# A change to a kernel

A Trainium2 kernel in raw Bass. Each change is traced through the code before it is run; then its result is given, and at the end why.

## The inputs

From the reference program:

~~~python
D_MODEL = 1024
BATCH = 1
SEQ = 128
DEPTH = 2
DEC_BATCH = 1
DEC_SEQ = 512
PAST_LEN = 128
GRID_W = 64
ROPE_THETA = 10000.0
EPS = 1e-6
Q_BLOCK = 128
N_BRANCH = 4
BRANCH_W = D_MODEL // 4
GDN_HEADS = 4
GDN_DK = BRANCH_W // GDN_HEADS
GDN_DV = BRANCH_W // GDN_HEADS
GDN_CHUNK = 64
CONV_K = 5
DIFF_HEADS = 4
DIFF_DV = BRANCH_W // DIFF_HEADS
DIFF_DQK = DIFF_DV // 2
SGU_GROUPS = 4
SGU_DIM = BRANCH_W // SGU_GROUPS
SPATIAL_CHUNK = 128
GQA_HEADS = 4
GQA_KV_HEADS = 2
GQA_DH = BRANCH_W // GQA_HEADS
N_GROUPS = 4
EXPERTS_PER_GROUP = 4
N_EXPERTS = N_GROUPS * EXPERTS_PER_GROUP
TOP_K_INNER = 2
D_EXPERT = D_MODEL // 4
IN_COLS = sum(IN_WIDTHS)
kernel_name = 'hybrid_diffusion_prefix_trunk'
~~~

The reference program's inputs, by name, type and shape:

~~~text
x_prompt: float32 [1, 128, 1024]
x_sample: float32 [1, 512, 1024]
state_gdn: float32 [1, 2, 2, 4, 64, 64]
cache_diff_k: float32 [1, 2, 128, 4, 64]
cache_diff_v: float32 [1, 2, 128, 4, 64]
cache_gqa_k: float32 [1, 2, 128, 2, 64]
cache_gqa_v: float32 [1, 2, 128, 2, 64]
c: float32 [1, 1024]
c_ctx: float32 [1024]
ada_w: float32 [2, 1024, 6144]
ada_b: float32 [2, 6144]
norm1: float32 [2, 1024]
norm2: float32 [2, 1024]
w_in: float32 [2, 1024, 6928]
gdn_conv: float32 [2, 5, 768]
gdn_a_log: float32 [2, 2, 4]
gdn_dt_bias: float32 [2, 2, 4]
gdn_norm: float32 [2, 64]
diff_lambda: float32 [2, 4, 32]
diff_norm: float32 [2, 64]
sgu_norm: float32 [2, 256]
sgu_ws: float32 [2, 4, 128, 128]
sgu_b: float32 [2, 4, 128]
gqa_qnorm: float32 [2, 64]
gqa_knorm: float32 [2, 64]
w_branch: float32 [2, 4, 256, 1024]
w_out: float32 [2, 1024, 1024]
moe_wg: float32 [2, 1024, 4]
moe_bg: float32 [2, 4]
moe_we: float32 [2, 1024, 16]
moe_be: float32 [2, 16]
moe_w1: float32 [2, 16, 1024, 256]
moe_w3: float32 [2, 16, 1024, 256]
moe_w2: float32 [2, 16, 256, 1024]
final_norm: float32 [1024]
~~~

## The kernel

This version passes the check below. Parts that the changes do not touch are left out, as marked.

~~~python
import math
from contextlib import ExitStack
import numpy as np
import concourse.bass as bass
from concourse import mybir
F32 = mybir.dt.float32
I32 = mybir.dt.int32
ALU = mybir.AluOpType
ACT = mybir.ActivationFunctionType
AX = mybir.AxisListType
P = 128
D = 1024
KD = D // P
# ... lines 14 to 16 left out
NT = T // P
EPS = 1e-6
GRID_W = 64
H = 4
DK = 64
NQKV = 6
CONV = 5
CONV_IN = CTX + LAT + 4 * (CONV // 2)
CONV_OUT = CONV_IN - 2 * (CONV // 2)
QKV_COLS = NQKV * P
TOK_COLS = 2064
GATE_COL = QKV_COLS + TOK_COLS
C_GATE, C_AB, C_QB, C_KB, C_VB, C_U, C_V, C_QD, C_KD, C_VD = 0, 256, 272, 528, 784, 1040, 1296, 1552, 1808, 1936
NE, NG, EPG, FE = 16, 4, 4, 256
HS = 64
HU = 36
MT = HU // 2
NS = 6
VISITS = HU // NS
# ... lines 36 to 42 stand in the diff
    i = np.arange(P)
    lower = (i[:, None] >= i[None, :])
    upper = (i[:, None] <= i[None, :])
    parts, at, where = [], 0, {}
    def put(name, a):
        nonlocal at
        a = np.asarray(a, np.float32).reshape(P, -1)
        where[name] = (at, a.shape[1])
        at += a.shape[1]
        parts.append(a)
    put("ident", np.eye(P))
    put("ones", np.ones((P, P)))
    put("blockones", (i[:, None] // DK) == (i[None, :] // DK))
    put("tri0", upper)
    put("tri1", lower)
    put("neg0", np.where(upper, 0, MASKED))
    put("neg1", np.where(lower, 0, MASKED))
    put("before", i[:, None] < i[None, :])
    masks = []
    for s in LEVELS:
        pair = (i[:, None] // (2 * s)) == (i[None, :] // (2 * s))
# ... lines 64 to 69 stand in the diff
        nf = d // 4
        inv = (np.float32(10000.0) ** (-np.arange(nf, dtype=np.float32) / np.float32(nf))).astype(np.float32)
        ar, ac = row[:, None] * inv[None, :], col[:, None] * inv[None, :]
        c = np.concatenate([np.cos(ar), np.cos(ar), np.cos(ac), np.cos(ac)], 1)
        s = np.concatenate([-np.sin(ar), np.sin(ar), -np.sin(ac), np.sin(ac)], 1)
        put("cos_" + name, c.reshape(NT - 1, P, d).transpose(1, 0, 2))
        put("sin_" + name, s.reshape(NT - 1, P, d).transpose(1, 0, 2))
    put("first", np.tile(4.0 - np.arange(4), (P, 1)))
    put("tile_no", np.tile(np.arange(HU), (P, 1)))
    put("steps", np.tile(HS * np.arange(MAXT), (P, 1)))
# ... lines 80 to 87 left out
MODB = XT + KD * T
PTOK = MODB + 4 * D
MERGED = PTOK
OT = PTOK + NT * D
QPRE = PTOK + NT * TOK_COLS
OALL = QPRE + NQKV * CONV_IN
RING = OALL + NT * D
# ... lines 95 to 97 left out
class Own:
    def __init__(self, eng, sem):
        self.eng, self.sem, self.n = eng, sem, {}
    def tell(self, ins, sem):
        self.n[sem.name] = self.n.get(sem.name, 0) + 1
        ins.then_inc(sem, 1)
        self.eng.wait_ge(sem, self.n[sem.name])
    def link(self, ins):
        self.tell(ins, self.sem)
    def send(self, ins, sem):
        self.n[sem.name] = self.n.get(sem.name, 0) + 1
        ins.then_inc(sem, 1)
    def settle(self, sem):
        self.eng.wait_ge(sem, self.n[sem.name])
def build(nc, a, outs, where):
    ctx = ExitStack()
    ds = bass.ds
    with ctx:
# ... lines 116 to 128 left out
        psum = ctx.enter_context(nc.psum_tensor("psum", [P, 8, 512], F32))
# ... lines 130 to 135 left out
        def c_(name):
            at, w = where[name]
            return consts[:, at:at + w]
        def ar(at, *shape):
            n = int(np.prod(shape))
            v = arena[:, at:at + n]
            if len(shape) == 2:
                v = v.rearrange("p (a b) -> p a b", b=shape[1])
            elif len(shape) == 3:
                v = v.rearrange("p (a b c) -> p a b c", b=shape[1], c=shape[2])
            return v
# ... lines 147 to 154 left out
        def bank(i, n=1):
            return psum[:, i:i + n, :].rearrange("p a b -> p (a b)")
        ident, ones = c_("ident"), c_("ones")
# ... lines 158 to 166 left out
        Q = {n: ctx.enter_context(nc.semaphore(n)) for n in "scat g0 g1 f0 f1 f2 f3 wa0 wa1 wa2 wa3 wa4 wa5 wb0 wb1 wb2 wb3 wb4 wb5".split()}
# ... lines 168 to 176 left out
        def bc(v, shape, axis):
            return v.unsqueeze(axis).broadcast_to([P, *shape])
# ... lines 179 to 182 left out
        rows = ar(PTOK + NT * D, 6, 256)
# ... lines 184 to 195 left out
        def load_ada_half(sp, S, layer, n):
# ... lines 197 to 199 left out
            src = a["ada_w"][ds(layer, 1), kh * 512:(kh + 1) * 512, i * D:(i + 1) * D]
            sp.dma_start(ada_ring[n % 3], src.rearrange("a (k p) n -> p (a k) n", p=P)).then_inc(S[f"aw{n % 3}"], 16)
# ... lines 202 to 211 left out
        def ada_row(own, S, i, where_of):
            b, c0 = where_of(i)
            add = nc.vector.tensor_tensor(rows[:, i, :], psum[:, b, c0:c0 + 256], ada_b[:, i, :], ALU.add)
# ... lines 215 to 220 left out
        def store_ada(sp, S, layer):
            sp.wait_ge(S["row_done"], 6)
            for c in range(4):
                for st in range(2):
                    sp.dma_start(mod_rows[ds(layer, 1), st, :].rearrange("a (i c j) -> c a i j", i=6, c=4)[c],
                                 rows[CT * c + st:CT * c + st + 1, :, :]).then_inc(S["stored_mod"], 16)
# ... lines 227 to 276 left out
                act.dma_start(h[:, 1:NT, :], a["x_sample"][0].rearrange("(t p) d -> p t d", p=P)).then_inc(S0["loaded"], 16)
                act.dma_start(consts[:, :], a["consts"]).then_inc(S0["loaded"], 16)
                act.dma_start(ids[:, :], a["ids"]).then_inc(S0["loaded"], 16)
                act.wait_ge(S0["loaded"], 64)
# ... lines 281 to 287 stand in the diff
                        "vss")
        M = sems("merge", "lg0 lg1 lg2 h_in wo g1 wa0 wa1 own_a own_v own_p tr_ps tr_done sig up_ps prod sum "
                          "out_ps gprod")
        R = sems("route", "modb own_a own_v std xm xt_ps xt_done w_in lg_ps e_in e_out e2_in e2_out assign "
                          "rank_ps slots stored aw0 aw1 aw2 rows_in mod_ps row_done stored_mod")
        X = sems("exp", "f1 ids_in own_v st0 st1 xt_ps xt_done h_ps sig hdn "
                        "ht_ps ht_done y_ps y_v g2 fused")
        def modulate_tiles(eng_v, own, S, tmp, A_, B_, want=None):
            for t in range(NT):
# ... lines 297 to 301 left out
                own.tell(nc.vector.tensor_tensor(tmp[:, t % 2, :], tmp[:, t % 2, :], B_[:, st, :], ALU.add), S["xm"])
        GW = 256
# ... lines 304 to 310 left out
        def load_gate_weights(sp, sem, chunk):
            at = GATE_COL + chunk * GW
# ... lines 313 to 330 left out
        def gate_filler(pe, S, bank_of):
            issued = [0]
            def fill(n):
                for _ in range(min(n, GITEMS * KD - issued[0])):
                    i, k = issued[0] // KD, issued[0] % KD
                    c, part = i // PER_CHUNK, i % PER_CHUNK
                    if k == 0:
                        if part == 0 and c >= 2:
                            pe.wait_ge(S[f"gw{c % 2}"], 16 * (c // 2))
                        before = [j for j in range(i) if bank_of(j) == bank_of(i)]
                        if before:
                            pe.wait_ge(S["gl_done"], before[-1] + 1)
                    f, half = (part // 2) * P, (part % 2) * HT
                    ins = nc.tensor.matmul(psum[:, bank_of(i), 0:HT], gw[c % 2][:, k, f:f + P],
                                           gate_xt[:, k, half:half + HT], start=(k == 0), stop=(k == KD - 1))
                    if k == KD - 1:
                        ins.then_inc(S["gl_ps"], 1)
                    issued[0] += 1
            return fill
        def gate_evacuator(act, own, S, bank_of):
            copied = [0]
            def evac(n):
                n = min(n, GITEMS)
                for i in range(copied[0], n):
                    act.wait_ge(S["gl_ps"], i + 1)
                    if i >= 3:
                        act.wait_ge(S[f"gs{i % 3}"], 16 * (i // 3))
                    own.send(nc.scalar.activation(gout[:, i % 3, :], psum[:, bank_of(i), 0:HT], ACT.Copy), S["gl_done"])
                copied[0] = max(copied[0], n)
# ... lines 360 to 371 left out
        def load_modb(sp, sem, scale, shift):
            for j, (st, at) in enumerate(((0, scale), (1, scale), (0, shift), (1, shift))):
                sp.dma_start(modb[:, j, :], row_of(l, st, at * D)).then_inc(sem, 16)
        with nc.Block() as block:
# ... lines 376 to 402 left out
            def evacuate(i, copy):
                n, kind, x0, x1, x2 = items[i]
                src = psum[:, 4 + i % 4, :]
# ... lines 406 to 411 left out
            def _(pe):
# ... lines 413 to 420 left out
                def project(i):
                    n, kind, x0, x1, x2 = items[i]
# ... lines 423 to 459 left out
            def _(v):
# ... lines 461 to 468 left out
                for i in range(1, len(items), 2):
                    v.wait_ge(N1["proj_ps"], i + 1)
                    own.send(evacuate(i, lambda o, x: nc.vector.tensor_copy(o, x)), N1["evac_v"])
        qkv = ar(MODB, NQKV, CONV_OUT)
        o_all = ar(OALL, NT, D)
        g0 = RING
        kvtok = ar(g0, NT, 512)
        dtm = ar(g0 + 2560, 2, H, P)
        mm_ = ar(g0 + 3584, 2, H, P)
# ... lines 478 to 485 stand in the diff
        S_ = ar(g0 + 11264, 4, P)
        sig = ar(TMP, 2, CONV_OUT)
        convw = ar(TMP + 1300, CONV, NQKV)
# ... lines 489 to 494 left out
        gcols = sm(300, NT, 16)
        gbk = sm(380, NT, 16)
# ... lines 497 to 501 left out
        def pos(t):
            return 0 if t == 0 else 2 * (CONV // 2) + t * P
        def tiles_of(step):
# ... lines 505 to 518 stand in the diff
                clear(sp, "norm1")
                for k in range(CONV):
                    sp.dma_start(convw[:, k, :], a["gdn_conv"][ds(l, 1), k, :].rearrange("a (c p) -> p (a c)", p=P),
                                 allow_slow_non_contiguous=True).then_inc(G["conv_in"], 16)
                for dst, src in ((dtb, a["gdn_dt_bias"][ds(l, 1)].rearrange("a d h -> (a d h)")),
                                 (alog, a["gdn_a_log"][ds(l, 1)].rearrange("a d h -> (a d h)")),
                                 (gng, a["gdn_norm"][ds(l, 1)].rearrange("a d -> (a d)"))):
                    sp.dma_start(dst, src.partition_broadcast(P)).then_inc(G["tiny_in"], 16)
                move_gates(sp, G, 0, range(16))
                sp.wait_ge(G["s_new"], 8)
                for hf in range(2):
                    for d in range(2):
                        blocks = S_[hf * DK:(hf + 1) * DK, 2 * d:2 * d + 2, hf * DK:(hf + 1) * DK]
                        sp.dma_start(outs["state"][0, ds(l, 1), d, hf::2].rearrange("a c k v -> k (a c) v"), blocks)\
                          .then_inc(G["s_out"], 16)
                sp.wait_ge(G["s_out"], 64)
                for hf in range(2):
                    for d in range(2):
                        blocks = S_[hf * DK:(hf + 1) * DK, 2 * d:2 * d + 2, hf * DK:(hf + 1) * DK]
                        sp.dma_start(blocks, a["state_gdn"][0, ds(l, 1), d, hf::2].rearrange("a c k v -> k (a c) v"))\
                          .then_inc(G["s_in"], 16)
                sp.wait_ge(G["s_in"], 64)
# ... lines 541 to 543 left out
            def _(pe):
                fill = gate_filler(pe, G, gdn_gate_bank)
# ... lines 546 to 557 left out
                for t in range(NT):
                    if t >= 2:
                        pe.wait_ge(G["tr_done"], t - 1)
                    for c in range(4):
                        ins = nc.tensor.transpose(psum[:, 4 + t % 2, c * P:(c + 1) * P],
                                                  qkv[:, 2 + c, pos(t):pos(t) + P], ident)
                    ins.then_inc(G["tr_ps"], 1)
                    if t in (1, 3):
                        fill(KD)
                pe.wait_ge(G["la"], 1)
                for t in range(NT):
                    for d in range(2):
                        nc.tensor.matmul(psum[:, 0, t * 16 + 4 * d:t * 16 + 4 * d + 4], c_(f"tri{d}"),
                                         la[:, t, 4 * d:4 * d + 4], start=True, stop=True)
                    ins = nc.tensor.matmul(psum[:, 0, t * 16 + 8:t * 16 + 16], ones, la[:, t, :], start=True, stop=True)
# ... lines 573 to 579 stand in the diff
                            o = slice(hh * P, (hh + 1) * P)
                            ins = nc.tensor.matmul(psum[:, 4 + d, o],
                                                   la[:, t, 4 * d + hh:4 * d + hh + 1].broadcast_to([P, P]),
# ... lines 583 to 590 stand in the diff
                            pe.wait_ge(G["xt_new"], 2 * nl * step)
                        for d, t in enumerate(tiles):
                            for hh in range(H):
                                base, c = (hh % 2) * DK, hh // 2
                                kt = qkv[base:base + DK, 2 + c, pos(t):pos(t) + P]
                                other = qkv[base:base + DK, col + c, pos(t):pos(t) + P]
                                ins = nc.tensor.matmul(psum[:, first + hh % 2, (2 * d + c) * P:(2 * d + c + 1) * P],
# ... lines 598 to 625 stand in the diff
                                    nc.tensor.matmul(psum[:, 2 + d, o:o + DK], Xt[:, d, hh, :],
                                                     half(T_[:, d, hh, :], s, d), start=True, stop=True)
                                o += 256
                                ins = nc.tensor.matmul(psum[:, 2 + d, o:o + DK], T_[:, d, hh, :],
                                                       half(Xt[:, d, hh, :], s, 1 - d), start=True, stop=True)
                            ins.then_inc(G["u_ps"], 1)
                        fill(FILL_U)
                    pe.wait_ge(G["zero"], 1)
                    if step == 1:
                        pe.wait_ge(G["s_in"], 64)
                    for d, t in enumerate(tiles):
                        pe.wait_ge(G["xt_new"], (step * nl + nl - 1) * 2 + d + 1)
                        for c in range(2):
                            nc.tensor.matmul(psum[:, d, c * P:(c + 1) * P], qkv[:, 2 + c, pos(t):pos(t) + P],
# ... lines 640 to 643 left out
                        ins.then_inc(G["ksqs_ps"], 1)
                    fill(FILL_S)
                    for d, t in enumerate(tiles):
                        pe.wait_ge(G["r_new"], 2 * step + d + 1)
# ... lines 648 to 650 left out
                        ins.then_inc(G["y_ps"], 1)
                    fill(FILL_Y)
                    for d, t in enumerate(tiles):
                        pe.wait_ge(G["y_done"], 2 * step + d + 1)
                        pe.wait_ge(G["kd"], 2 * step + d + 1)
                        if step < NT - 1:
                            pe.wait_ge(G["gsub"], H * (2 * step + d + 3))
# ... lines 658 to 660 left out
                        ins.then_inc(G["st_ps"], 1)
# ... lines 662 to 664 left out
                        ins.then_inc(G["my_ps"], 1)
                fill(GITEMS * KD)
            @block.scalar
            def _(act):
                own = Own(act, G["own_a"])
                evac = gate_evacuator(act, own, G, gdn_gate_bank)
# ... lines 671 to 678 left out
                for c in range(4):
# ... lines 680 to 682 left out
                    own.tell(nc.scalar.activation(sig[:, c % 2, :], qkv[:, c, :], ACT.Square), G["sq"])
# ... lines 684 to 687 left out
                    evac(9 + c)
                act.wait_ge(G["ab_abs"], 1)
                own.link(nc.scalar.activation(abe, abx, ACT.Exp))
                own.tell(nc.scalar.activation(abe, abe, ACT.Ln, bias=one_col), G["ab_exp"])
                for t in range(NT):
                    act.wait_ge(G["tr_ps"], t + 1)
                    own.tell(nc.scalar.activation(kvtok[:, t, :], psum[:, 4 + t % 2, :], ACT.Copy), G["tr_done"])
                    evac(13 + t // 2)
                act.wait_ge(G["gcols"], 1)
# ... lines 697 to 718 stand in the diff
                        own.send(nc.scalar.activation(y_[:, d, :], psum[:, 2 + d, 0:256], ACT.Copy), G["y_done"])
                    evac(FILL_PRE + FILL_STEP * (step + 1) // KD)
                evac(GITEMS)
                act.wait_ge(G["oreduced"], 1)
# ... lines 723 to 725 left out
            def _(v):
# ... lines 727 to 731 left out
                own.tell(vec.memset(o_all[:, :, 0:256], 0.0), G["zero"])
                for c in range(NQKV):
                    own.link(vec.tensor_scalar(qkv[:, c, :], qpre[:, c, 0:CONV_OUT], conv_w(c, 0), None, ALU.mult))
                    for k in range(1, CONV):
                        ins = vec.scalar_tensor_tensor(qkv[:, c, :], qpre[:, c, k:k + CONV_OUT], conv_w(c, k),
                                                       qkv[:, c, :], ALU.mult, ALU.add)
                        (own.link if k < CONV - 1 else lambda x: own.tell(x, G["conv"]))(ins)
                own.link(vec.tensor_copy(ab, ptok[:, :, C_AB:C_AB + 16]))
                own.link(vec.tensor_tensor(ab[:, :, 0:8], ab[:, :, 0:8], bc(dtb, [NT, 8], 1), ALU.add))
                own.tell(vec.scalar_tensor_tensor(abx, ab, -1.0, ab, ALU.mult, ALU.min), G["ab_abs"])
                v.wait_ge(G["sqrt"], 1)
                for c in range(4):
                    v.wait_ge(G["sqrt"], c + 1)
                    own.link(vec.reciprocal(sig[:, c % 2, :], sig[:, c % 2, :]))
                    own.tell(vec.tensor_tensor(qkv[:, c, :], qkv[:, c, :], sig[:, c % 2, :], ALU.mult), G["qkn"])
                v.wait_ge(G["ab_exp"], 1)
                own.link(vec.scalar_tensor_tensor(la, ab[:, :, 0:8], 0.0, abe[:, :, 0:8], ALU.max, ALU.add))
                own.link(vec.tensor_tensor(la, la, bc(alog, [NT, 8], 1), ALU.mult))
                own.tell(vec.tensor_scalar(la, la, -1.0, None, ALU.mult), G["la"])
                own.link(vec.scalar_tensor_tensor(abx[:, :, 8:16], ab[:, :, 8:16], 0.0, abe[:, :, 8:16],
                                                  ALU.min, ALU.subtract))
# ... lines 753 to 761 stand in the diff
                        for hh in range(H):
                            own.send(vec.scalar_tensor_tensor(
# ... lines 764 to 771 stand in the diff
                    v.wait_ge(G["kk_ps"], step + 1)
                    for d in range(2):
                        own.send(vec.tensor_tensor(heads(bt[:, d]), prod(0, d), heads(dtm[:, d]), ALU.mult), G["bt"])
# ... lines 775 to 793 stand in the diff
                                         G["x_new"])
                            x = halves(Xt[:, d], s, 1 - d)
                            own.send(vec.tensor_tensor(x, x, blocks(psum[:, 2 + d, 256:512], s), ALU.subtract),
                                     G["xt_new"])
                    hd = lambda x: x.rearrange("p (a b) -> p a b", a=H)
                    for d, t in enumerate(tiles):
                        v.wait_ge(G["ksqs_ps"], 2 * step + d + 1)
                        egb = bc(eg[:, t, 4 * d:4 * d + 4], [H, DK], 2)
                        own.link(vec.tensor_tensor(hd(r_[:, d, :]), hd(psum[:, d, 0:256]), egb, ALU.mult))
                        own.send(vec.tensor_tensor(r_[:, d, :], kvtok[:, t, 256:512], r_[:, d, :], ALU.subtract),
                                 G["r_new"])
                    for d, t in enumerate(tiles):
                        egb = bc(eg[:, t, 4 * d:4 * d + 4], [H, DK], 2)
                        own.link(vec.tensor_tensor(hd(oq[:, d, :]), hd(psum[:, d, 256:512]), egb, ALU.mult))
                    for d, t in enumerate(tiles):
                        v.wait_ge(G["st_ps"], 2 * step + d + 1)
                        if step == 1 and d == 0:
                            v.wait_ge(G["s_in"], 64)
                        for c in range(2):
                            for hf in range(2):
                                q = slice(hf * DK, (hf + 1) * DK)
                                hh = 8 + 4 * d + 2 * c + hf
# ... lines 816 to 819 left out
                    for d, t in enumerate(tiles):
                        v.wait_ge(G["my_ps"], 2 * step + d + 1)
# ... lines 822 to 825 left out
                v.wait_ge(G["osum"], 1)
                own.tell(vec.tensor_reduce(oss, otmp.rearrange("p t (h d) -> p (t h) d", h=H), AX.X, ALU.add),
                         G["oreduced"])
                v.wait_ge(G["ostd"], 1)
                own.link(vec.reciprocal(oss, oss))
                for t in range(NT):
                    own.link(vec.tensor_tensor(oA(t), oA(t), bc(oss[:, t * H:(t + 1) * H], [H, DK], 2), ALU.mult))
                    own.link(vec.tensor_tensor(oA(t), oA(t), bc(gng, [H, DK], 1), ALU.mult))
# ... lines 834 to 837 left out
            @block.gpsimd
            def _(g):
                own = Own(g, G["own_p"])
# ... lines 841 to 849 stand in the diff
                        if step:
                            g.wait_ge(G["st_ps"], 2 * (step - 1) + d + 1)
                        own.send(nc.gpsimd.tensor_tensor(
                            kd_[:, d, :].rearrange("p (a b) -> p a b", a=H),
                            kvtok[:, t, 0:256].rearrange("p (a b) -> p a b", a=H),
                            bc(ekd[:, t, 4 * d:4 * d + 4], [H, DK], 2), ALU.mult), G["kd"])
                    for s in range(nl):
                        for d in range(2):
                            if s == 0:
# ... lines 859 to 868 stand in the diff
        qk = ar(g0, 7, QK_COLS)
        vcb, vcd = ar(g0 + 5376, 256), ar(g0 + 5632, 128)
        kcb, kcd = ar(g0 + 5760, 256), ar(g0 + 6016, 128)
        E2 = [ar(g0 + 6144, 2, 640), ar(TMP, 2, 640)]
        PT = [ar(g0 + 7424, 5, P), ar(TMP + 1280, 5, P)]
        ws = ar(g0 + 8064, H, P)
        wsT = ar(g0 + 8576, H, P)
        vn = ar(g0 + 9088, NT, 256)
        qdn = ar(g0 + 10368, NT, 384)
        rt1 = ar(MODB, NT, 512)
        rt2 = ar(MODB + 2560, 512)
        cb, sb_ = (c_(f"{x}_b").rearrange("p (t d) -> p t d", d=32) for x in ("cos", "sin"))
        cd, sd = (c_(f"{x}_d").rearrange("p (t d) -> p t d", d=64) for x in ("cos", "sin"))
# ... lines 882 to 903 left out
        with nc.Block() as block:
            @block.sync
            def _(sp):
                clear(sp, "gdn")
                for dst, src in ((qg, a["gqa_qnorm"]), (kg, a["gqa_knorm"]), (dng, a["diff_norm"]), (sgn, a["sgu_norm"])):
                    sp.dma_start(dst, src[ds(l, 1)].rearrange("a d -> (a d)").partition_broadcast(P)).then_inc(B["in_b"], 16)
# ... lines 910 to 915 left out
                for dst, src in ((kcb, a["cache_diff_k"]), (vcb, a["cache_diff_v"]), (kcd, a["cache_gqa_k"]),
                                 (vcd, a["cache_gqa_v"])):
                    sp.dma_start(dst, src[0, ds(l, 1)].rearrange("a s h d -> (a s) (h d)")).then_inc(B["in_ws"], 16)
                for dst, src in ((outs["dk"], ptok[:, 0, C_KB:C_KB + 256]), (outs["dv"], ptok[:, 0, C_VB:C_VB + 256]),
                                 (outs["gv"], ptok[:, 0, C_VD:C_VD + 128])):
                    sp.dma_start(dst[0, ds(l, 1)].rearrange("a s h d -> (a s) (h d)"), src).then_inc(B["ctx_out"], 16)
# ... lines 922 to 929 left out
            def _(pe):
                tr = nc.tensor.transpose
                fill = gate_filler(pe, B, att_gate_bank)
# ... lines 933 to 966 left out
                def scores(i):
                    for n in units_of[i]:
# ... lines 969 to 971 left out
                        if j < H:
                            hh = 2 * j + u
                            chunk, kchunk, base, w = hh // 4, 4 + hh // 4, 32 * (hh % 4), 32
                        else:
                            g = j - H
                            chunk, kchunk, base, w = 2 + g % 2, 6, DK * (g // 2), DK
# ... lines 978 to 997 left out
                def values(i):
# ... lines 999 to 1001 left out
                    if i:
                        pe.wait_ge(B["o_done"], i)
# ... lines 1004 to 1027 left out
            def _(act):
                own = Own(act, B["own_a"])
                evac = gate_evacuator(act, own, B, att_gate_bank)
# ... lines 1031 to 1081 left out
            def _(v):
# ... lines 1083 to 1126 left out
                def combine(i):
# ... lines 1128 to 1130 left out
                    if i >= 2:
                        v.wait_ge(B["o_done"], i - 1)
# ... lines 1133 to 1141 left out
                def outputs(i):
                    t, j = att_items[i]
                    v.wait_ge(B["o_ps"], i + 1)
                    at = (256 + j * DK) if j < H else (768 + (j - H) * DK)
# ... lines 1146 to 1202 left out
        with nc.Block() as block:
            @block.sync
            def _(sp):
                clear(sp, "att")
                for i in range(2 * H):
# ... lines 1208 to 1214 left out
                    at = n * KD + c * 4
# ... lines 1216 to 1373 left out
                    nc.tensor.matmul(o, c_("before"), assign[:, t, :], start=(t == 0), stop=True)
# ... lines 1375 to 1509 left out
        with nc.Block() as block:
            @block.sync
            def _(sp):
# ... lines 1513 to 1519 left out
                sp.wait_ge(X["y_ps"], MT)
# ... lines 1521 to 1523 left out
            def _(g):
# ... lines 1525 to 1534 left out
                def load_down(u):
                    if u >= NS:
                        g.wait_ge(X["y_ps"], (u - NS) // 2 + 1)
# ... lines 1538 to 1571 left out
            def _(pe):
# ... lines 1573 to 1600 left out
                def down(j):
# ... lines 1602 to 1615 left out
                    ins.then_inc(X["y_ps"], 1)
# ... lines 1617 to 1627 left out
            def _(act):
                def evac_x(j):
# ... lines 1630 to 1632 left out
                    nc.scalar.activation(xgT[:, j % 2, :], bank(0, 2), ACT.Copy).then_inc(X["xt_done"], 1)
                evac_x(0)
                for j in range(MT + 1):
# ... lines 1636 to 1642 left out
                    if j < MT:
                        act.wait_ge(X["ht_ps"], j + 1)
                        if j >= 1:
                            act.wait_ge(X["y_ps"], j)
                        nc.scalar.activation(hT, psum[:, 2 + j % 2, 0:256], ACT.Copy)\
                            .then_inc(X["ht_done"], 1)
                    if j >= 1:
                        act.wait_ge(X["y_v"], j)
                        for hf in range(2):
                            at = unit_of(2 * (j - 1) + hf) * HS
                            act.dma_start(y_rows[at:at + HS, :], yv[hf * HS:(hf + 1) * HS, (j - 1) % 2, :])\
                               .then_inc(stX[(j - 1) % 2], 16)
                for t in range(NT):
                    f1 = fin[2 * (t % 4)]
                    act.wait_ge(fX[t % 4], 32 * (t // 4 + 1))
                    nc.scalar.activation(f1, f1, ACT.Copy, scale=wtop[:, t, 0:1]).then_inc(X["f1"], 1)
            @block.vector
            def _(v):
                vec = nc.vector
                def store_y(j):
                    v.wait_ge(X["y_ps"], j + 1)
# ... lines 1664 to 1687 left out
        F = sems("fin", "gain own_a own_v std done out")
# ... lines 1689 to 1691 left out
        with nc.Block() as block:
            @block.sync
            def _(sp):
                sp.dma_start(fgain, a["final_norm"].partition_broadcast(P)).then_inc(F["gain"], 16)
                for t in range(NT):
                    sp.wait_ge(F["done"], t + 1)
# ... lines 1698 to 1729 left out
    given.update(consts=table, layer_consts=layer, ids=ids)
# ... lines 1731 to 1737 left out
~~~

## The check

Each version is built for the chip and then run in the instruction-level simulator with its race detector on. The run must end, and the outputs must be finite and agree with the reference within bounds. A version can fail by a data race, a semaphore race, a deadlock, NaN or inf, wrong values, a read of memory that it has not written, or a refusal by the build. The simulator fills memory that was never written with NaN and refuses most reads of bytes that still belong to an earlier tile.

## Change 1, to the kernel above

~~~diff
--- before.py
+++ after.py
@@ -36,7 +36,9 @@
 PASSES = NS // 2
 MAXT = T // HS
 CT = 32
-LEVELS = [1, 2, 4, 8, 16, 32, 64]
+LEVELS = [16, 32, 64]
+BW = 16
+NB = P // BW
 MASKED = -1e30
 BIG = 1e30
 def constants():
@@ -64,6 +66,7 @@
         row_hi, col_hi = (i[:, None] // s) % 2, (i[None, :] // s) % 2
         masks += [pair & (row_hi == 0) & (col_hi == 1), pair & (row_hi == 1) & (col_hi == 0)]
     put("levels", np.stack(masks, 1))
+    put("diag", (i[:, None] // BW) == (i[None, :] // BW))
     tok = np.arange(LAT)
     row, col = (tok // GRID_W).astype(np.float32), (tok % GRID_W).astype(np.float32)
     for name, d in (("b", 32), ("d", 64)):
@@ -281,7 +284,7 @@
         N1 = sems("norm1", "h_out gate_w modb w0 w1 w2 own_a own_v std xm xt_ps xt_done proj_ps evac_a evac_v")
         G = sems("gdn", "gl_ps gl_done gw0 gw1 gs0 gs1 gs2 conv_in tiny_in own_a own_v own_p conv sig silu sq ssq sqrt qkn tr_ps tr_done ab_abs "
                         "ab_exp la gcol_ps gcols gexps g_ps kk_ps kq_ps gsub dt bt mm bs t_ps t_done u_ps x_new xt_new "
-                        "ksqs_ps r_new y_ps y_done my_ps o_done kd st_ps s_new s_in s_out zero osum oreduced "
+                        "xt0 x0_ps x0 g16_ps kk16_ps kk16 e16_in e16_out d16 lb_ps x16 picks ksqs_ps r_new y_ps y_done my_ps o_done kd st_ps s_new s_in s_out zero osum oreduced "
                         "ostd osig ofin")
         B = sems("att", "gl_ps gl_done gw0 gw1 gs0 gs1 gs2 in_b in_ws own_a own_v own_p sq rstd_in rstd qd_ready roped tr_ps tr_done ctx_out sc_ps "
                         "mx e comb rl pt_ps pt_done o_ps o_done wt_ps wt_done vn z_ps z_done lam_e lam ssd sstd "
@@ -478,8 +481,16 @@
         bt = ar(g0 + 4608, 2, H, P)
         bs = ar(g0 + 5632, 2, H, P)
         X_ = ar(g0 + 6656, 2, H, P)
-        Xt = ar(g0 + 7680, 2, H, P)
+        Xts = [ar(g0 + 7680, 2, H, P), ar(QPRE, 2, H, P)]
         T_ = ar(g0 + 8704, 2, H, P)
+        NTH = NT * H
+        D16 = ar(QPRE, BW, 2, NTH)
+        kk16 = ar(QPRE + 640, BW, NTH)
+        kkt = ar(QPRE + 960, H, P)
+        X16 = [ar(QPRE + 1472 + d * 320, BW, NTH) for d in range(2)]
+        xd = ar(QPRE + 2112, BW, NTH)
+        gg = ar(QPRE + 2432, 2, 2 * NTH)
+        eye16 = ar(QPRE + 2512, BW)
         r_ = ar(g0 + 9728, 2, 256)
         y_ = ar(g0 + 10240, 2, 256)
         kd_ = ar(g0 + 10752, 2, 256)
@@ -505,14 +516,31 @@
             return (0, 0) if step == 0 else (step, NT - step)
         conv_w = lambda c, k: convw[:, k, c:c + 1]
         gdn_gate_bank = lambda i: 6 + i % 2
-        FILL_PRE, FILL_KK, FILL_T, FILL_U, FILL_S, FILL_Y = 15, 3, 2, 1, 2, 2
-        FILL_STEP = FILL_KK + FILL_T + (len(LEVELS) - 1) * (FILL_T + FILL_U) + FILL_S + FILL_Y
+        FILL_PRE, FILL_KK, FILL_X, FILL_T, FILL_U, FILL_S, FILL_Y = 18, 4, 3, 2, 2, 2, 3
+        FILL_STEP = FILL_KK + FILL_X + len(LEVELS) * (FILL_T + FILL_U) + FILL_S + FILL_Y
         def half(x, s, which):
             return x.rearrange("p (b w c) -> p b w c", w=2, c=LEVELS[s])[:, :, which, :]
         def halves(x, s, which):
             return x.rearrange("p h (b w c) -> p h b w c", w=2, c=LEVELS[s])[:, :, :, which, :]
         def blocks(x, s):
             return x.rearrange("p (h b c) -> p h b c", h=H, c=LEVELS[s])
+        nl = len(LEVELS)
+        same_block = c_("diag")
+        picks = ar(g0 + 6656, BW, P)
+        row_of_block = lambda r: picks[:, r, :]
+        lb_at, used = {}, [0, 0, 0, 0, 0]
+        for q in range(BW - 1):
+            n = (BW - 1 - q) * NTH
+            b = next(b for b in (0, 1, 2, 3, 4) if used[b] + n <= 512 and (used[b] == 0 or used[b] + n <= 512))
+            lb_at[q] = (b, used[b])
+            used[b] += n
+        def lb(q):
+            b, at = lb_at[q]
+            n = BW - 1 - q
+            return psum[:, b, at:at + n * NTH].rearrange("p (i b) -> p i b", b=NTH)
+        def later(d, q):
+            r = q if d == 0 else BW - 1 - q
+            return r, (slice(r + 1, BW) if d == 0 else slice(0, r))
         with nc.Block() as block:
             @block.sync
             def _(sp):
@@ -573,7 +601,6 @@
                 ins.then_inc(G["gcol_ps"], 1)
                 pe.wait_ge(G["tr_done"], NT)
                 pe.wait_ge(G["gcols"], 1)
-                nl = len(LEVELS)
                 def decay_rows(step):
                     for d, t in enumerate(tiles_of(step)):
                         for hh in range(H):
@@ -583,8 +610,37 @@
                                                    c_(f"tri{d}"), start=True, stop=True)
                         ins.then_inc(G["g_ps"], 1)
                 decay_rows(0)
+                for t in range(NT):
+                    if t >= 2:
+                        pe.wait_ge(G["kk16"], t - 1)
+                    for hh in range(H):
+                        base, c = (hh % 2) * DK, hh // 2
+                        kt = qkv[base:base + DK, 2 + c, pos(t):pos(t) + P]
+                        ins = nc.tensor.matmul(psum[:, hh % 2, (2 * (t % 2) + c) * P:(2 * (t % 2) + c + 1) * P],
+                                               kt, kt, start=True, stop=True)
+                    ins.then_inc(G["kk16_ps"], 1)
+                    if t == 1:
+                        pe.wait_ge(G["picks"], 1)
+                        for r in range(BW):
+                            ins = nc.tensor.matmul(psum[:, 2 + r // 12, (r % 12) * 2 * NTH:(r % 12 + 1) * 2 * NTH],
+                                                   row_of_block(r), gg[:, 0, :], start=True, stop=True)
+                        ins.then_inc(G["g16_ps"], 1)
+                fill(2 * KD)
+                pe.wait_ge(G["d16"], 1)
+                pe.wait_ge(G["gsub"], 2 * H)
+                for d in range(2):
+                    for q in range(BW - 1):
+                        if d:
+                            pe.wait_ge(G["x16"], q + 1)
+                        r, rows = later(d, q)
+                        nc.tensor.matmul(lb(q), row_of_block(r), D16[:, rows, d, :], start=True, stop=True)\
+                            .then_inc(G["lb_ps"], 1)
+                    if d == 0:
+                        fill(KD)
+                pe.wait_ge(G["x16"], 2 * (BW - 1))
                 for step in range(NT):
                     tiles = tiles_of(step)
+                    Xt = Xts[step % 2]
                     for S_free, first, col in (("s_new", 0, 2), ("o_done", 2, 0)):
                         if step:
                             pe.wait_ge(G[S_free], (8 if first == 0 else 2) * step)
@@ -598,28 +654,33 @@
                                                        kt, other, start=True, stop=True)
                         ins.then_inc(G["kk_ps"] if first == 0 else G["kq_ps"], 1)
                     fill(FILL_KK)
+                    pe.wait_ge(G["bt"], 2 * step + 2)
+                    for d in range(2):
+                        pe.wait_ge(G["xt0"], 2 * step + d + 1)
+                        for hh in range(H):
+                            ins = nc.tensor.transpose(psum[:, d, hh * P:(hh + 1) * P], Xt[:, d, hh, :], ident)
+                        ins.then_inc(G["x0_ps"], 1)
+                    fill(FILL_X)
                     for s in range(nl):
                         for d in range(2):
-                            n = (step * nl + s) * 2 + d
-                            pe.wait_ge(G["bs"], n + 1)
+                            pe.wait_ge(G["bs"], (step * nl + s) * 2 + d + 1)
                             if s == 0:
-                                pe.wait_ge(G["bt"], 2 * step + 2)
-                            if s:
+                                pe.wait_ge(G["x0"], 2 * step + d + 1)
+                            else:
                                 pe.wait_ge(G["x_new"], (step * (nl - 1) + s - 1) * 2 + d + 1)
                             for hh in range(H):
-                                rhs = ident if s == 0 else X_[:, d, hh, :]
-                                ins = nc.tensor.matmul(psum[:, d, hh * P:(hh + 1) * P], bs[:, d, hh, :], rhs,
-                                                       start=True, stop=True)
+                                ins = nc.tensor.matmul(psum[:, d, hh * P:(hh + 1) * P], bs[:, d, hh, :],
+                                                       X_[:, d, hh, :], start=True, stop=True)
                             ins.then_inc(G["t_ps"], 1)
-                        if s == 2 and step < NT - 1:
+                        if s == 0 and step < NT - 1:
                             decay_rows(step + 1)
                         fill(FILL_T)
                         if s == 0:
                             pe.wait_ge(G["mm"], 2 * step + 2)
-                            continue
                         for d in range(2):
-                            pe.wait_ge(G["xt_new"], (step * nl + s - 1) * 2 + d + 1)
-                            pe.wait_ge(G["t_done"], (step * (nl - 1) + s - 1) * 2 + d + 1)
+                            if s:
+                                pe.wait_ge(G["xt_new"], (step * nl + s - 1) * 2 + d + 1)
+                            pe.wait_ge(G["t_done"], (step * nl + s) * 2 + d + 1)
                             for hh in range(H):
                                 o = hh * DK
                                 if s < nl - 1:
@@ -697,22 +758,36 @@
                 own.link(nc.scalar.activation(eg, gcols[:, :, 0:8], ACT.Exp))
                 own.link(nc.scalar.activation(ekd[:, :, 0:8], gbk[:, :, 8:16], ACT.Exp))
                 own.tell(nc.scalar.activation(ekd[:, :, 8:16], gcols[:, :, 8:16], ACT.Exp), G["gexps"])
-                nl = len(LEVELS)
                 def decays(step):
                     for d in range(2):
                         act.wait_ge(G["gsub"], H * (2 * step + d + 1))
                         own.send(nc.scalar.activation(dtm[:, d], dtm[:, d], ACT.Exp), G["dt"])
                 decays(0)
+                act.wait_ge(G["e16_in"], 1)
+                own.send(nc.scalar.activation(D16.rearrange("p i d b -> p (i d b)"), D16.rearrange("p i d b -> p (i d b)"),
+                                              ACT.Exp), G["e16_out"])
+                act.wait_ge(G["lb_ps"], 1)
+                evac(17)
+                act.wait_ge(G["lb_ps"], BW)
+                evac(18)
                 for step in range(NT):
-                    for s in range(1, nl):
+                    done = FILL_PRE * KD + FILL_STEP * step + FILL_KK
+                    for d in range(2):
+                        act.wait_ge(G["x0_ps"], 2 * step + d + 1)
+                        own.send(nc.scalar.activation(X_[:, d].rearrange("p a b -> p (a b)"), psum[:, d, :],
+                                                      ACT.Copy), G["x0"])
+                    evac(done // KD)
+                    done += FILL_X
+                    for s in range(nl):
                         for d in range(2):
                             act.wait_ge(G["t_ps"], (step * nl + s) * 2 + d + 1)
-                            if s >= 2:
-                                act.wait_ge(G["u_ps"], (step * (nl - 1) + s - 2) * 2 + d + 1)
+                            if s >= 1:
+                                act.wait_ge(G["u_ps"], (step * nl + s - 1) * 2 + d + 1)
                             own.send(nc.scalar.activation(T_[:, d].rearrange("p a b -> p (a b)"), psum[:, d, :],
                                                           ACT.Copy), G["t_done"])
-                        evac(FILL_PRE + (FILL_STEP * step + FILL_KK + FILL_T + s * (FILL_T + FILL_U)) // KD)
-                        if s == 4 and step < NT - 1:
+                        evac(done // KD)
+                        done += FILL_T + FILL_U
+                        if s == 1 and step < NT - 1:
                             decays(step + 1)
                     for d in range(2):
                         act.wait_ge(G["y_ps"], 2 * step + d + 1)
@@ -753,9 +828,11 @@
                 v.wait_ge(G["gcol_ps"], 1)
                 own.link(vec.tensor_copy(gcols, psum[:, 0, 0:NT * 16].rearrange("p (t x) -> p t x", t=NT)))
                 own.link(vec.tensor_tensor(gbk[:, :, 0:8], gcols[:, :, 0:8], abx[:, :, 8:16], ALU.subtract))
+                for n, src in ((0, gcols), (1, gbk)):
+                    own.link(vec.tensor_copy(gg[:, n, :].rearrange("p (d t h) -> p d t h", d=2, t=NT),
+                                             src[:, :, 0:8].rearrange("p t (d h) -> p d t h", d=2)))
                 own.tell(vec.tensor_tensor(gbk[:, :, 8:16], gcols[:, :, 8:16], gbk[:, :, 0:8], ALU.subtract), G["gcols"])
                 v.wait_ge(G["gexps"], 1)
-                nl = len(LEVELS)
                 def decay_exponents(step):
                     for d, t in enumerate(tiles_of(step)):
                         v.wait_ge(G["g_ps"], 2 * step + d + 1)
@@ -764,8 +841,38 @@
                                 dtm[:, d, hh, :], psum[:, 4 + d, hh * P:(hh + 1) * P],
                                 gbk[:, t, 4 * d + hh:4 * d + hh + 1], c_(f"neg{d}"), ALU.subtract, ALU.add), G["gsub"])
                 decay_exponents(0)
+                for t in range(NT):
+                    v.wait_ge(G["kk16_ps"], t + 1)
+                    pair = psum[:, 0:2, 2 * (t % 2) * P:2 * (t % 2 + 1) * P].rearrange("p r (c i) -> p r c i", c=2)
+                    own.tell(vec.tensor_tensor(kkt.rearrange("p (c r) i -> p r c i", r=2), pair,
+                                               same_block.unsqueeze(1).unsqueeze(1).broadcast_to([P, 2, 2, P]), ALU.mult),
+                             G["kk16"])
+                    own.link(vec.tensor_reduce(kk16[:, :, t * H:(t + 1) * H].rearrange("p i h -> p h i"),
+                                               kkt.rearrange("p h (b i) -> p h i b", b=NB), AX.X, ALU.add))
+                v.wait_ge(G["g16_ps"], 1)
+                flat = lambda r0, r1: D16[:, r0:r1].rearrange("p i d b -> p i (d b)")
+                own.link(vec.tensor_tensor(flat(0, 12), psum[:, 2, 0:24 * NTH].rearrange("p (i b) -> p i b", i=12),
+                                           bc(gg[:, 1, :], [12, 2 * NTH], 1), ALU.subtract))
+                own.tell(vec.tensor_tensor(flat(12, 16), psum[:, 3, 0:8 * NTH].rearrange("p (i b) -> p i b", i=4),
+                                           bc(gg[:, 1, :], [4, 2 * NTH], 1), ALU.subtract), G["e16_in"])
+                own.link(vec.tensor_reduce(eye16, ident.rearrange("p (b i) -> p i b", b=NB), AX.X, ALU.add))
+                for d in range(2):
+                    own.link(vec.tensor_copy(X16[d], bc(eye16, [BW, NTH], 2)))
+                v.wait_ge(G["e16_out"], 1)
+                for d in range(2):
+                    ins = vec.scalar_tensor_tensor(D16[:, :, d, :], D16[:, :, d, :], 1.0, kk16, ALU.min, ALU.mult)
+                    own.link(ins) if d == 0 else own.tell(ins, G["d16"])
+                for d in range(2):
+                    for q in range(BW - 1):
+                        r, rows = later(d, q)
+                        n = BW - 1 - q
+                        v.wait_ge(G["lb_ps"], (BW - 1) * d + q + 1)
+                        own.link(vec.tensor_tensor(xd[:, 0:n, :], lb(q), bc(X16[d][:, r, :], [n, NTH], 1), ALU.mult))
+                        own.tell(vec.tensor_tensor(X16[d][:, rows, :], X16[d][:, rows, :], xd[:, 0:n, :], ALU.subtract),
+                                 G["x16"])
                 for step in range(NT):
                     tiles = tiles_of(step)
+                    Xt = Xts[step % 2]
                     heads = lambda x: x.rearrange("p (c r) i -> p r c i", r=2)
                     prod = lambda b, d: psum[:, b:b + 2, 2 * d * P:2 * (d + 1) * P].rearrange("p r (c i) -> p r c i", c=2)
                     v.wait_ge(G["dt"], 2 * step + 2)
@@ -775,19 +882,14 @@
                     v.wait_ge(G["kq_ps"], step + 1)
                     for d in range(2):
                         own.send(vec.tensor_tensor(heads(mm_[:, d]), prod(2, d), heads(dtm[:, d]), ALU.mult), G["mm"])
-                    idb = bc(ident, [H, P], 1)
                     for s in range(nl):
-                        if s == 3 and step < NT - 1:
+                        if s == 1 and step < NT - 1:
                             own.settle(G["mm"])
                             decay_exponents(step + 1)
                         for d in range(2):
+                            v.wait_ge(G["u_ps"], (step * nl + s) * 2 + d + 1)
                             if s == 0:
-                                v.wait_ge(G["t_ps"], (step * nl) * 2 + d + 1)
-                                own.send(vec.tensor_tensor(X_[:, d], idb, psum[:, d, :].rearrange(
-                                    "p (a b) -> p a b", a=H), ALU.subtract), G["x_new"])
-                                own.send(vec.tensor_tensor(Xt[:, d], idb, bs[:, d], ALU.subtract), G["xt_new"])
-                                continue
-                            v.wait_ge(G["u_ps"], (step * (nl - 1) + s - 1) * 2 + d + 1)
+                                v.wait_ge(G["xt0"], 2 * step + d + 1)
                             if s < nl - 1:
                                 x = halves(X_[:, d], s, d)
                                 own.send(vec.tensor_tensor(x, x, blocks(psum[:, 2 + d, 0:256], s), ALU.subtract),
@@ -841,9 +943,21 @@
                 for c in range(NQKV):
                     g.wait_ge(G["sig"], c + 1)
                     own.tell(nc.gpsimd.tensor_tensor(qkv[:, c, :], qkv[:, c, :], sig[:, c % 2, :], ALU.mult), G["silu"])
-                nl = len(LEVELS)
+                own.send(nc.gpsimd.tensor_copy(picks.rearrange("p r (b c) -> p r b c", b=NB),
+                                               ident.rearrange("p (b r) -> p r b", b=NB).unsqueeze(3)
+                                                   .broadcast_to([P, BW, NB, BW])), G["picks"])
                 g.wait_ge(G["tr_done"], NT)
                 g.wait_ge(G["gexps"], 1)
+                def spread(step):
+                    for d, t in enumerate(tiles_of(step)):
+                        own.send(nc.gpsimd.tensor_tensor(
+                            Xts[step % 2][:, d].rearrange("p h (b i) -> p h b i", b=NB),
+                            X16[d][:, :, t * H:(t + 1) * H].rearrange("p i h -> p h i").unsqueeze(2)
+                                .broadcast_to([P, H, NB, BW]),
+                            same_block.rearrange("p (b i) -> p b i", b=NB).unsqueeze(1).broadcast_to([P, H, NB, BW]),
+                            ALU.mult), G["xt0"])
+                g.wait_ge(G["x16"], 2 * (BW - 1))
+                spread(0)
                 for step in range(NT):
                     tiles = tiles_of(step)
                     for d, t in enumerate(tiles):
@@ -859,10 +973,12 @@
                                 g.wait_ge(G["bt"], 2 * step + d + 1)
                             else:
                                 g.wait_ge(G["t_ps"], (step * nl + s - 1) * 2 + d + 1)
-                                if s == 1:
-                                    g.wait_ge(G["xt_new"], (step * nl) * 2 + d + 1)
                             own.send(nc.gpsimd.tensor_tensor(bs[:, d], bt[:, d], bc(levels[:, s, d, :], [H, P], 1),
                                                              ALU.mult), G["bs"])
+                    if step < NT - 1:
+                        if step >= 1:
+                            g.wait_ge(G["y_ps"], 2 * step)
+                        spread(step + 1)
                 g.wait_ge(G["o_done"], 2 * NT)
                 own.tell(nc.gpsimd.tensor_tensor(otmp, o_all[:, :, 0:256], o_all[:, :, 0:256], ALU.mult), G["osum"])
         QK_COLS = T + P
~~~

### Trace

1. The hunks, in order.
- `LEVELS` becomes [16, 32, 64], so nl = 3; new `BW` = 16, `NB` = 8.
- New constant `diag`.
- New semaphores in G: xt0, x0_ps, x0, g16_ps, kk16_ps, kk16, e16_in, e16_out, d16, lb_ps, x16, picks.
- `Xt` becomes `Xts`, the second copy at QPRE; D16, kk16, kkt, X16, xd, gg, eye16 are laid from QPRE onward.
- New FILL constants; `picks` at g0 + 6656; `lb_at` over banks 0 to 4; `later`.
- PE: kk16 matmuls into banks 0 and 1, g16 matmuls into banks 2 and 3, lb matmuls; per step, transposes of Xt into bank d; new waits.
- ACT: Exp on D16, copies into X_, new evac counts.
- DVE: gg, kkt, kk16, D16, X16 elimination; the s == 0 branch is removed.
- Pool: the picks copy, `spread`, the xt_new wait is removed.

2. Sizes. kvtok is `ar(g0, NT, 512)` and dtm starts at g0 + 2560, so NT = 5 and NTH = 20. D16 takes 640 floats at QPRE + 0, kk16 640 to 960, kkt 960 to 1472, X16[0] 1472 to 1792, X16[1] 1792 to 2112, xd to 2432, gg to 2512, eye16 to 2528. Xts[1] takes QPRE + 0 to 1024, over D16, kk16 and the start of kkt. It is first written by `spread(1)`, after `g.wait_ge(G["x16"], 2 * (BW - 1))`. By x16 = 30 the DVE has finished with those three, and the PE's reads of D16 came before lb_ps = 30. X16 lies beyond 1024 and survives. The last printed reader of qpre is the linked DVE conv loop, earlier on the DVE. The region is 6 × CONV_IN = 3888 floats, enough.

3. Is `picks`, which shares X_'s bytes, ordered? Pool writes it with `own.send(..., G["picks"])`, and the PE waits picks ≥ 1. ACT writes X_ after x0_ps ≥ 1. That transpose is issued after `pe.wait_ge(G["x16"], 30)`, which follows completion of every lb matmul. That wait closes it.

4. The kk16 loop on the PE. For t = 0, hh = 0..3 write bank hh % 2, columns c·128, so banks 0 and 1, columns 0 to 256; then kk16_ps = 1. For t = 1 the columns are (2 + c)·128, so banks 0 and 1 again, columns 256 to 512. The only wait on the DVE is `if t >= 2: pe.wait_ge(G["kk16"], t - 1)`, so t = 1 is issued with none. On the DVE, t = 0 waits kk16_ps ≥ 1 and reads `psum[:, 0:2, 0:256]` on all 128 partitions, then raises kk16 to 1. Does anything keep the PE's t = 1 writes apart from that read? The read follows t = 0's last matmul only. The t = 1 matmuls wait for nothing from the DVE. `t % 2` alternates columns inside the same two banks, not banks.

5. Later trips. t = 2 waits kk16 ≥ 1 and writes columns 0 to 256, while the DVE's t = 1 read of columns 256 to 512 is ordered only by kk16_ps ≥ 2. t = 4 waits kk16 ≥ 3 and overlaps the t = 3 read likewise. The byte reuse is guarded; the banks are not. The Trainium skill, page "PSUM — Partial Sum Buffer", states that two engines on one bank and quadrant collide even at disjoint columns, and that the guard must be by bank and quadrant, not by address. Both accesses cover all four quadrants. Each of the four adjacent pairs of trips is an unordered PE write against a DVE read of banks 0 and 1. The passing transposes alternate real banks (`4 + t % 2`); this loop does not.

6. Does the same pattern occur in the lb loop? Sizes are 300, 280, ... 20 columns. q0 goes to bank 0 (0 to 300), q1 bank 1, q2 bank 2 (260), q3 bank 2 (260 to 500), q4 bank 1 (280 to 500), q5 bank 0 (300 to 500), q6, q7, q8 bank 3 (0 to 480), q9 to q13 bank 4 (0 to 400), q14 bank 3 (480 to 500). For d = 0 the PE issues all fifteen without a wait, and the DVE reads lb(0) in bank 0 after lb_ps ≥ 1 while q5 writes bank 0. For d = 1, q0 waits x16 ≥ 1 and writes bank 0 while the DVE may read lb(5) of d = 0 there. This is the same fault a second time. Byte reuse is safe: d = 1, q waits x16 ≥ q + 1, and bank 4 is freed by `gsub ≥ 2 * H`.

7. The g16 matmuls. r = 11 ends at column 480 in bank 2, r = 12..15 fill 0 to 160 in bank 3, matching the DVE's 24·NTH and 8·NTH. gg is linked before the `gcols` tell, which the PE has waited for. The DVE reads after g16_ps, once all are done. No conflict here.

8. Can the prologue block? The PE raises g16_ps at t = 1, before its first kk16 wait. The DVE finishes five trips, tells e16_in, ACT raises e16_out after `decays(0)`, the DVE tells d16. `evac(17)` comes after lb_ps ≥ 1; the fills ahead of it, `fill(2 * KD)` and `fill(KD)`, need gl_done of items two back. Some of the earlier fills, and GITEMS, are in lines left out. FILL_PRE rises from 15 to 18, equal to the three added items. FILL_STEP = 4 + 3 + 12 + 2 + 3 = 24 = 3·KD, as the old 3 + 2 + 18 + 2 + 2 = 27 less three. The last evac of a step, 18 + 3(step + 1), is covered once `fill(FILL_Y)` is issued. No cycle shows.

9. Step counters with nl = 3. u_ps now rises at every s: six a step, matching `(step * nl + s) * 2 + d + 1` on the DVE and `s - 1` on ACT. t_done is six a step, xt_new six, x_new four: at step 4, s = 2, d = 1 the PE waits (8 + 1)·2 + 2 = 20, the total. x0, xt0 and x0_ps are two a step. `spread(step + 1)` waits y_ps ≥ 2·step, the end of step − 1's use of that Xts copy. These counts can all be met.

10. The removed Pool wait on xt_new guarded the DVE's read of bs, which is gone with its branch. ACT's write of X_[:, d] at step 1 follows x0_ps, issued after bt ≥ 4; the DVE's last X_ update of step 0 was awaited by the PE through x_new. The s = 0 write of T_ no longer waits on u_ps, but t_ps follows PE waits on s_new, downstream of those matmuls.

11. Legality and values. Pool touches only SBUF. Each new DVE instruction takes one PSUM input. Exp of D16 may overflow in unused entries; `ALU.min` with 1.0 clamps its output only after the Exp, before the product.

12. Weighing. The counters close and no operand looks refused. The first fault met is in the kk16 loop: the t = 1 matmuls into banks 0 and 1 are unordered against the DVE's t = 0 read on every schedule, and the lb loop repeats it. Whether the race detector checks by bank or by byte, the Trainium skill does not say; the check lists a bank conflict as a race. The forecast is a data race on PSUM banks 0 and 1.

Verdict before the run: it fails with a data race (chance of passing: 27 in 100).

### Result

The version failed with a data race.

~~~text
PsumBankConflict: PSUM bank conflict (core 0): DVE READ(psum) and the earlier PE WRITE(psum) both use PSUM bank 0, partitions 0-31, and nothing orders them: the earlier instruction is PE instruction #706 and engine DVE is only synchronized with PE instructions through #703.
Prior Instruction I-1463 :  PE Matmult out=[dt.float32@psum_set+384:[[4096, 128], [1, 128]]] in=[dt.float32@arena_set+7184:[[43264, 64], [1, 128]], dt.float32@arena_set+7184:[[43264, 64], [1, 128]]] start_tensor_calc=True stop_tensor_calc=True tile_size=(64, 128) tile_position=(0, 0) 
Current Instruction I-2962 : DVE TensorTensor wait:S[a44]>=1 out=[dt.float32@arena_set+20496:[[43264, 128], [128, 2], [256, 2], [1, 128]]] in=[dt.float32@psum_set:[[4096, 128], [512, 2], [1, 256]], dt.float32@consts_set+1792:[[2738, 128], [0, 2], [0, 2], [1, 128]]] op=AluOpType.mult  update:S[a45]++1
~~~

## Why change 1 failed

Another version passed the same check. Against the failing version (the hunks that bear on the fault; one other is left out):

~~~diff
--- before.py
+++ after.py
@@ -528,12 +528,13 @@
         same_block = c_("diag")
         picks = ar(g0 + 6656, BW, P)
         row_of_block = lambda r: picks[:, r, :]
-        lb_at, used = {}, [0, 0, 0, 0, 0]
+        lb_at, lb_last, b, at = {}, {}, 0, 0
         for q in range(BW - 1):
             n = (BW - 1 - q) * NTH
-            b = next(b for b in (0, 1, 2, 3, 4) if used[b] + n <= 512 and (used[b] == 0 or used[b] + n <= 512))
-            lb_at[q] = (b, used[b])
-            used[b] += n
+            if at + n > 512:
+                b, at = b + 1, 0
+            lb_at[q], lb_last[b], at = (b, at), q, at + n
+        LBB = b + 1
         def lb(q):
             b, at = lb_at[q]
             n = BW - 1 - q
@@ -613,28 +614,29 @@
                 for t in range(NT):
                     if t >= 2:
                         pe.wait_ge(G["kk16"], t - 1)
+                    half_ = 2 * (t % 2)
                     for hh in range(H):
                         base, c = (hh % 2) * DK, hh // 2
                         kt = qkv[base:base + DK, 2 + c, pos(t):pos(t) + P]
-                        ins = nc.tensor.matmul(psum[:, hh % 2, (2 * (t % 2) + c) * P:(2 * (t % 2) + c + 1) * P],
+                        ins = nc.tensor.matmul(psum[:, half_ + hh % 2, c * P:(c + 1) * P],
                                                kt, kt, start=True, stop=True)
                     ins.then_inc(G["kk16_ps"], 1)
-                    if t == 1:
-                        pe.wait_ge(G["picks"], 1)
-                        for r in range(BW):
-                            ins = nc.tensor.matmul(psum[:, 2 + r // 12, (r % 12) * 2 * NTH:(r % 12 + 1) * 2 * NTH],
-                                                   row_of_block(r), gg[:, 0, :], start=True, stop=True)
-                        ins.then_inc(G["g16_ps"], 1)
+                pe.wait_ge(G["picks"], 1)
+                pe.wait_ge(G["gsub"], 2 * H)
+                for r in range(BW):
+                    ins = nc.tensor.matmul(psum[:, 4 + r // 12, (r % 12) * 2 * NTH:(r % 12 + 1) * 2 * NTH],
+                                           row_of_block(r), gg[:, 0, :], start=True, stop=True)
+                ins.then_inc(G["g16_ps"], 1)
                 fill(2 * KD)
                 pe.wait_ge(G["d16"], 1)
-                pe.wait_ge(G["gsub"], 2 * H)
                 for d in range(2):
                     for q in range(BW - 1):
-                        if d:
-                            pe.wait_ge(G["x16"], q + 1)
+                        if d and lb_at[q][1] == 0:
+                            pe.wait_ge(G["x16"], lb_last[lb_at[q][0]] + 1)
                         r, rows = later(d, q)
-                        nc.tensor.matmul(lb(q), row_of_block(r), D16[:, rows, d, :], start=True, stop=True)\
-                            .then_inc(G["lb_ps"], 1)
+                        ins = nc.tensor.matmul(lb(q), row_of_block(r), D16[:, rows, d, :], start=True, stop=True)
+                        if q == lb_last[lb_at[q][0]]:
+                            ins.then_inc(G["lb_ps"], 1)
                     if d == 0:
                         fill(KD)
                 pe.wait_ge(G["x16"], 2 * (BW - 1))
@@ -843,7 +845,7 @@
                 decay_exponents(0)
                 for t in range(NT):
                     v.wait_ge(G["kk16_ps"], t + 1)
-                    pair = psum[:, 0:2, 2 * (t % 2) * P:2 * (t % 2 + 1) * P].rearrange("p r (c i) -> p r c i", c=2)
+                    pair = psum[:, 2 * (t % 2):2 * (t % 2) + 2, 0:2 * P].rearrange("p r (c i) -> p r c i", c=2)
                     own.tell(vec.tensor_tensor(kkt.rearrange("p (c r) i -> p r c i", r=2), pair,
                                                same_block.unsqueeze(1).unsqueeze(1).broadcast_to([P, 2, 2, P]), ALU.mult),
                              G["kk16"])
@@ -851,22 +853,24 @@
                                                kkt.rearrange("p h (b i) -> p h i b", b=NB), AX.X, ALU.add))
                 v.wait_ge(G["g16_ps"], 1)
                 flat = lambda r0, r1: D16[:, r0:r1].rearrange("p i d b -> p i (d b)")
-                own.link(vec.tensor_tensor(flat(0, 12), psum[:, 2, 0:24 * NTH].rearrange("p (i b) -> p i b", i=12),
+                own.link(vec.tensor_tensor(flat(0, 12), psum[:, 4, 0:24 * NTH].rearrange("p (i b) -> p i b", i=12),
                                            bc(gg[:, 1, :], [12, 2 * NTH], 1), ALU.subtract))
-                own.tell(vec.tensor_tensor(flat(12, 16), psum[:, 3, 0:8 * NTH].rearrange("p (i b) -> p i b", i=4),
-                                           bc(gg[:, 1, :], [4, 2 * NTH], 1), ALU.subtract), G["e16_in"])
+                own.link(vec.tensor_tensor(flat(12, 16), psum[:, 5, 0:8 * NTH].rearrange("p (i b) -> p i b", i=4),
+                                           bc(gg[:, 1, :], [4, 2 * NTH], 1), ALU.subtract))
+                d_all = D16.rearrange("p i d b -> p (i d b)")
+                own.tell(vec.tensor_scalar(d_all, d_all, 0.0, None, ALU.min), G["e16_in"])
                 own.link(vec.tensor_reduce(eye16, ident.rearrange("p (b i) -> p i b", b=NB), AX.X, ALU.add))
                 for d in range(2):
                     own.link(vec.tensor_copy(X16[d], bc(eye16, [BW, NTH], 2)))
                 v.wait_ge(G["e16_out"], 1)
                 for d in range(2):
-                    ins = vec.scalar_tensor_tensor(D16[:, :, d, :], D16[:, :, d, :], 1.0, kk16, ALU.min, ALU.mult)
+                    ins = vec.tensor_tensor(D16[:, :, d, :], D16[:, :, d, :], kk16, ALU.mult)
                     own.link(ins) if d == 0 else own.tell(ins, G["d16"])
                 for d in range(2):
                     for q in range(BW - 1):
                         r, rows = later(d, q)
                         n = BW - 1 - q
-                        v.wait_ge(G["lb_ps"], (BW - 1) * d + q + 1)
+                        v.wait_ge(G["lb_ps"], LBB * d + lb_at[q][0] + 1)
                         own.link(vec.tensor_tensor(xd[:, 0:n, :], lb(q), bc(X16[d][:, r, :], [n, NTH], 1), ALU.mult))
                         own.tell(vec.tensor_tensor(X16[d][:, rows, :], X16[d][:, rows, :], xd[:, 0:n, :], ALU.subtract),
                                  G["x16"])
~~~

The kk16 loop alternated columns inside two banks, not banks. The prior instruction writes `psum_set+384`: bank 0, column (2 + 1)·128, so t = 1, hh = 2. That fits #706, three after #703, the last t = 0 matmul, which raises kk16_ps to 1. The DVE waits only for that count (`wait:S[a44]>=1`) and reads columns 0 to 256 of banks 0 and 1. The PE guard `if t >= 2` lets t = 1 go unchecked.

The rule is in the message and in the Trainium skill, "PSUM — Partial Sum Buffer": two engines must be ordered per bank and quadrant, even at disjoint columns. By that page an overlap on a chip raises `PSUM_COLLISION` and corrupts reads (not run).

The repair is a cure. `psum[:, half_ + hh % 2, ...]` and the new `pair` put odd trips in banks 2 and 3, and the `kk16` wait covers reuse two trips later. The g16 matmuls move to banks 4 and 5, behind `gsub`.

The lb fault the trace named is gone from the passing version: q is packed in order over banks 0 to 5, lb_ps rises only at `lb_last`, the DVE waits per bank, and d = 1 waits x16 past a bank's last reader.

The trace in hindsight. The forecast was right. Steps 4 and 5 decided it, and the message settles step 12's doubt: the detector checks by bank and quadrant.

Step 8, "the fills ahead of it, `fill(2 * KD)` and `fill(KD)`": `fill(KD)` is issued after all fifteen d = 0 matmuls and likely depends on `evac(17)`; the step rested on left-out fill counts.

Step 10, "no longer waits on u_ps": the old loop began at s = 1, and that first write had no such wait (`if s >= 2`).

Step 3, "`picks`, which shares X_'s bytes": `picks` is 16 × 128 = 2048 floats from g0 + 6656, so it also covers `Xts[0]` at g0 + 7680; the step missed that overlap, which Pool's wait for x16 = 30 before `spread(0)` orders.

Step 12, "the check lists a bank conflict as a race": the printed check names no bank conflict; only the result shows that it counts as a data race.

Step 6's packing recounts correctly; that conflict is not run. Step 11's "one PSUM input" should read at most one: several new DVE instructions, such as the `gg` copies, take none. Step 11's trust in clamping after Exp is not run; the passing version clamps before Exp.

To carry over. When a change double-buffers PSUM between the PE and a reading engine, compute the bank of each trip: the alternation must change the bank or the quadrants, not only the columns, unless the writes and reads that share a bank and quadrant are ordered by waits. Where several outputs share a bank and quadrant, the reader's semaphore must follow the last write into that bank, unless the later writes wait for the reader.
